# A change to a kernel

A Trainium2 kernel in raw Bass. Each change is traced through the code before it is run; then its result is given, and at the end why.

## The inputs

From the reference program:

~~~python
D_MODEL = 1024
BATCH = 1
SEQ = 1024
DEPTH = 1
DEC_BATCH = 8
DEC_SEQ = 4
PAST_LEN = 2048
PAGE_SIZE = 128
ATT_HEADS = 8
ATT_DH = 64
ATT_VD = 2 * ATT_DH
QK_WIDTH = ATT_HEADS * 2 * ATT_DH
ATT_WIDTH = ATT_HEADS * ATT_VD
ROPE_THETA = 10000.0
Q_BLOCK = 128
GM_GROUPS = 8
GM_CHUNK = 128
GM_WIDTH = 1024
GM_GC = GM_WIDTH // GM_GROUPS
SPLITS = (QK_WIDTH, 2 * QK_WIDTH, 2 * QK_WIDTH + ATT_WIDTH, 2 * QK_WIDTH + ATT_WIDTH + 2 * GM_WIDTH)
IN_WIDTH = SPLITS[-1] + 2 * D_MODEL
PEER_HEADS = 8
PEER_NKEYS = 128
PEER_EXPERTS = PEER_NKEYS * PEER_NKEYS
PEER_DKEY = 256
PEER_DHALF = PEER_DKEY // 2
PEER_TOPK = 16
PEER_TOK_BLOCK = 256
EPS = 1e-6
kernel_name = "hybrid_diffattn_gmlp_peer_step"
~~~

The reference program's inputs, by name, type and shape:

~~~text
x_prompt: float32 [1, 1024, 1024]
x_sample: float32 [8, 4, 1024]
cache_k: float32 [1, 160, 128, 8, 2, 64]
cache_v: float32 [1, 160, 128, 8, 128]
page_table: int32 [8, 16]
c_prompt: float32 [1, 1024]
c_sample: float32 [8, 1024]
w_ada: float32 [1, 1024, 6144]
b_ada: float32 [1, 6144]
norm1_g: float32 [1, 1024]
w_in: float32 [1, 1024, 7168]
q_norm_g: float32 [1, 64]
k_norm_g: float32 [1, 64]
lambda_q1: float32 [1, 64]
lambda_k1: float32 [1, 64]
lambda_q2: float32 [1, 64]
lambda_k2: float32 [1, 64]
subln_g: float32 [1, 128]
gm_v_norm_g: float32 [1, 128]
gm_ws: float32 [1, 8, 128, 128]
gm_bs: float32 [1, 8, 128]
w_att_out: float32 [1, 1024, 1024]
w_gm_out: float32 [1, 1024, 1024]
w_out: float32 [1, 1024, 1024]
norm2_g: float32 [1, 1024]
peer_w_q: float32 [1, 1024, 2048]
peer_subkeys: float32 [1, 8, 2, 128, 128]
peer_u: float32 [1, 16384, 1024]
peer_v: float32 [1, 16384, 1024]
~~~

## The kernel

This version passes the check below. Parts that the changes do not touch are left out, as marked.

~~~python
from contextlib import ExitStack
import concourse.bass as bass
from concourse import mybir
F32 = mybir.dt.float32
F32R = mybir.dt.float32r
U32 = mybir.dt.uint32
I32 = mybir.dt.int32
ALU = mybir.AluOpType
ACT = mybir.ActivationFunctionType
AX = mybir.AxisListType
P = 128
D = 1024
KD = D // P
NP = 1024
PT = NP // P
NSEQ, NDEC = 8, 4
NS = NSEQ * NDEC
NT = NP + NS
# ... lines 19 to 21 left out
H, DH, VD = 8, 64, 128
# ... lines 23 to 29 left out
PH, NKEYS, TOPK = 8, 128, 16
SLOTS = PH * TOPK
# ... lines 32 to 43 left out
def front_phase(nc, g):
# ... lines 45 to 52 left out
    NM = CB // DH
    NG = CB // P
    BLOCKS = (4, 0, 5, 1, 10, 2, 8, 3, 11, 6, 9, 7, 12, 13)
    with ExitStack() as ctx:
# ... lines 57 to 71 left out
        ss = sb("z_sumsq", [P, NM])
# ... lines 73 to 102 left out
        s_id, s_mp, s_sq, s_sqrt, s_rec, s_xn, s_h, s_ht, s_htc = [
# ... lines 104 to 130 left out
        with nc.Block() as block:
# ... lines 132 to 285 left out
            def _(act):
# ... lines 287 to 314 left out
                def evacuate(n):
# ... lines 316 to 319 left out
                    if kind in ("rope", "gate_v"):
# ... lines 321 to 325 left out
                        nc.scalar.activation(sd[0:r, 0:m], ss[0:r, 0:m], ACT.Sqrt, bias=eps[0:r, :], scale=scale).then_inc(s_std, 1)
# ... lines 327 to 358 left out
            def _(dve):
# ... lines 360 to 372 left out
                def mod_rows(q):
# ... lines 374 to 380 left out
                    if q != 1:
                        half = slice(64, 128) if q == 0 else slice(0, 64)
                        dve.wait_ge(s_mod, q + 1)
                        nc.vector.scalar_tensor_tensor(out=mod[half, :], in0=mod[half, :], scalar=1.0, in1=gain[half, :],
# ... lines 385 to 393 left out
                for t in range(TILES):
# ... lines 395 to 399 left out
                    nc.vector.reciprocal(rstd[0:r, t % 2, :], ms[0:r, t % 2, :]).then_inc(s_rec, 1)
                    dve.wait_ge(s_rec, t + 1)
# ... lines 402 to 410 left out
                for m in range(2):
                    for c, lo, other in ((0, 0, 0), (0, hd, hd), (1, 0, hd), (1, hd, 0)):
                        table = cs[:, 0:PT, m, c, lo:lo + hd]
                        last = nc.vector.tensor_tensor(table, table, gains[:, m, other:other + hd].unsqueeze(1).broadcast_to([P, PT, hd]), ALU.mult)
                        table = cs[0:NS, PT, m, c, lo:lo + hd]
# ... lines 416 to 423 left out
                def step(kind, gain, t, j, raw, before):
# ... lines 425 to 432 left out
                    nc.vector.tensor_reduce(ss[0:r, 0:m], q3, AX.X, ALU.add).then_inc(s_ss, 1)
# ... lines 434 to 442 left out
                    else:
# ... lines 444 to 447 left out
                        for lo, other in ((0, hd), (hd, 0)):
                            sn = cs[0:r, t, gain, 1, lo:lo + hd].unsqueeze(1).broadcast_to([r, m, hd])
                            link(nc.vector.tensor_tensor(b3[:, :, lo:lo + hd], z3[:, :, other:other + hd], sn, ALU.mult))
# ... lines 451 to 469 left out
def every(kind, p):
    n = {"att": lambda: att_steps(p), "mix": lambda: MIX_STEPS + (EARLY_STEPS if p in FUSED else 0), "satt": lambda: SATT_STEPS}[kind]()
    return [(kind, p, k) for k in range(n)]
# ... lines 473 to 480 left out
def timetable(parts):
# ... lines 482 to 485 left out
    for tick, steps in ticks.items():
        for n in range(TICK * len(steps)):
            slots.setdefault(TICK * tick + n // len(steps), []).append(steps[n // TICK] + (n % TICK,))
    return ticks, slots
def tail_phase(nc, g):
    HP = 2 * PH
    LOWEST = -3.4e38
    RU = RV = 8
    CH = 16
    QS = P // NS
    KS = SLOTS // QS
    GP4 = 4
    NU = [SLOTS] * PT + [KS]
    NV = [P] * PT + [NS]
    U0 = [sum(NU[:t]) for t in range(TILES + 1)]
    V0 = [sum(NV[:t]) for t in range(TILES + 1)]
    WCH = [n // CH for n in NU]
    W0 = [sum(WCH[:t]) for t in range(TILES + 1)]
    S0, S1 = 36, 84
    WQ = 4
    HB = CB // P
    WR = 3
    NW = 20
    KP, VP = 4, 6
    SBANKS = 3
    KR = 2
    TPT = P // TICK
    MIXED = att_steps(0) + 33
    MAIN = every("att", 0) + every("mix", 0)
    FRONT = spread(MAIN[0:MIXED], every("satt", 0)) + MAIN[MIXED:]
    BACK = ((every("mix", 1), 0, 41),
# ... lines 517 to 523 stand in the diff
        return GROUPS_ATT[p]
    def head_no(p, h):
        return p * H + h
    def step_no(p, n):
        return H * sum(len(GROUPS_ATT[x]) for x in range(p)) + n
    def rounds(t):
        return -(-(t + 1) // HB)
    def units(kind, p, k):
        out = []
        if kind == "att":
            L, N = len(tiles_of(p)), H * len(tiles_of(p))
            tile = lambda n: tiles_of(p)[n % L]
            if 0 <= k - 4 < N:
                out += [("d", p, k - 4, c) for c in range(rounds(tile(k - 4)))]
            if 0 <= k - 5 < N:
                out += [("o", p, k - 5)]
            if k % L == 0 and k // L < H:
                out += [("k", p, k // L, c) for c in range(rounds(tiles_of(p)[-1]))] + [("q", p, k // L)]
            if 0 <= k - 1 < N:
                out += [("s", p, k - 1, m, c) for m in range(2) for c in range(rounds(tile(k - 1)))]
        if kind == "mix":
# ... lines 545 to 558 left out
        if kind == "satt":
            if k == 1:
                out += [("sq",)]
            if 0 <= k - 2 < 4 * NSEQ:
                out += [("ss", k - 2)] + ([("sn", (k - 2) // 4)] if (k - 2) % 4 == 3 else [])
# ... lines 564 to 569 left out
    for step in FRONT + [step for steps, _, _ in BACK for step in steps]:
# ... lines 571 to 609 left out
    with ExitStack() as ctx:
# ... lines 611 to 613 left out
        prob_sample = [sb(n, [P, HP * NKEYS + NDEC]) for n in ("scores", "scores_rest")]
        rest = prob_sample[1][:, 0:HP * NKEYS].rearrange("p (n c) -> p n c", c=NKEYS)
        top = sb("half_top", [P, HP, TOPK])
        topi, topf = sb("half_top_i", [P, HP, TOPK], U32), sb("half_top_f", [P, HP, TOPK])
        best, besti = sb("best", [P, PH, TOPK]), sb("best_i", [P, PH, TOPK], U32)
        part, partf = sb("best_part", [P, 2, SLOTS], U32), sb("best_part_f", [P, 2, SLOTS])
        key = sb("best_key", [P, 2, SLOTS])
        first, total, rec = sb("best_first", [P, PH]), sb("gate_sum", [P, PH]), sb("gate_rec", [P, PH])
        gate = sb("gates", [P, 2, SLOTS])
        idxf, idx = sb("experts_f", [P, SLOTS]), sb("experts", [P, 2, SLOTS], U32)
# ... lines 624 to 628 left out
        a, ge, w = sb("a_now", [P, SLOTS]), sb("gelu_now", [P, SLOTS]), sb("w_now", [P, SLOTS])
# ... lines 630 to 654 left out
        A, B, M, U, V, wr, kr, qTs, sc_odd = arena(
            ("turned_a", [P, KD, QB]), ("turned_b", [P, KD, QB]), ("mixed", [P, 2, D]), ("u_then_b", [P, 2, D]),
            ("v_then_a", [P, 2, D]), ("weights", [P, WR, KD, QB]), ("subkeys", [P, KR, 2, NKEYS]),
            ("queryT", [P, 2, QB]), ("scores_odd", [P, HP * NKEYS]))
        def scores_of(f):
            return prob_sample[0][:, 0:HP * NKEYS] if f % 2 == 0 else sc_odd[:]
# ... lines 661 to 699 left out
        s_fh, s_exh = g.sem("f_first_half"), g.sem("f_first_half_gate_exp")
        FH_BEST, FH_DIFFERENCE, FH_PART, FH_FLOAT, FH_EXPERTS_F, FH_EXPERTS, FH_SUM, FH_REC, FH_GATES = 1, 2, 4, 5, 6, 7, 8, 9, 10
        s_h = [g.sem(f"f_h2_rows{n}") for n in range(2)]
        s_ta, s_mr, s_tb, s_ti, s_tf, s_cand, s_ba, s_bm, s_bb, s_bi, s_b0, s_df, s_ex, s_part, s_pf, s_hot, s_pick, s_key2, s_idf, s_idx = [
            g.sem("f_" + n) for n in ("top_a", "top_removed", "top_b", "top_index", "top_float", "candidates", "best_a", "best_removed",
                                      "best_b", "best_index", "best_first", "gate_difference", "gate_exp", "part", "part_float", "onehot",
                                      "picked", "keys", "experts_float", "experts")]
        s_sum, s_rec, s_gate, s_it, s_itc, s_pk = [
# ... lines 708 to 729 left out
        with nc.Block() as block:
            @block.sync
            def _(sp):
# ... lines 733 to 741 left out
                def qk_load(p, h):
                    n, tl = head_no(p, h), tiles_of(p)
                    k = tl[-1] + 1
                    if h == 0 and p > 0:
                        sp.wait_ge(s_xst, 16 * 2 * tiles_of(p)[0])
                        filled(sp, ("S", tiles_of(p)[0] // 2 - 1, PH - 1))
# ... lines 748 to 759 left out
                def att(p, k):
# ... lines 761 to 772 left out
                    if k >= 7 and (k - 7) % L == L - 1 and h < H:
                        n = head_no(p, h)
                        taken(sp, ("o", p, h * L + L - 1))
                        sp.dma_start(g.att[tl[0] * P:(tl[-1] + 1) * P, h * P:(h + 1) * P].rearrange("(t p) c -> p t c", p=P),
# ... lines 777 to 790 left out
                def mix(m, k):
                    tl = PAIRS_MIX[m]
                    at = lambda a_, t, c=0: a_[t * P:t * P + rows(t), c:c + D]
                    if k == 0:
# ... lines 795 to 801 left out
                        if m > 0:
                            filled(sp, ("S", m - 1, PH - 1))
                        for i, t in enumerate(tl):
# ... lines 805 to 807 left out
                            sp.dma_start(M[0:r, i, :], at(g.att, t)).then_inc(s_ml[i], 16)
# ... lines 809 to 843 left out
                    if KR <= k - 24 < PH:
# ... lines 845 to 851 left out
                background = {"att": att, "mix": mix}
# ... lines 853 to 859 left out
                for kind, p, k in FRONT:
                    if kind != "satt":
                        background[kind](p, k)
                    if (kind, k) == ("mix", 33):
# ... lines 864 to 889 left out
                                             g.mod[1 + 2 * j + n:2 + 2 * j + n, cols].broadcast_to([NDEC, D])).then_inc(s_g2, 16)
                for t in range(TILES):
                    for tick in range(TPT if t < PT else 0):
                        for kind, p, k in AT_TICK.get(t * TPT + tick, ()):
                            background[kind](p, k)
                        if tick == (21 if t in LATE else 2) and 1 <= t < PT:
                            sp.wait_ge(s_u, U0[t])
                            load_h2(t + 1)
                        if tick == 3 and t >= 2:
                            store_y(t - 2)
                        if tick == 6 and t >= 2:
                            next_x2(t - 2)
                store_y(PT - 2)
                next_x2(PT - 2)
                store_y(PT - 1)
                next_x2(PT - 1)
                store_y(PT)
                sp.wait_ge(s_st, 16 * (PT + GP4))
                sp.wait_ge(s_res, 16)
            @block.gpsimd
# ... lines 910 to 918 stand in the diff
                        pool.wait_ge(s_u, n + 1 - RU)
                    col = idx[:, t % 2, s:s + 1] if t < PT else idx_s[:, s:s + 1]
                    pool.indirect_dma_start(ur[:, slot, :], None, g.peer_u,
                                            bass.IndirectOffsetOnAxis(ap=col, axis=0)).then_inc(s_ur[slot], 16)
                def v_rows(t, i):
                    n, k = V0[t] + i, token(t, i)
                    if i == 0:
                        pool.wait_ge(s_itc, t + 1)
                    other, slot, lap, used = v_place(n)
                    if n == VLAST + RV:
                        filled(pool, ("S", len(PAIRS_MIX) - 1, PH - 1))
                        pool.wait_ge(s_xst, 16 * 2 * TILES)
                    if n >= RV and used:
                        pool.wait_ge(s_v, used)
                    pool.indirect_dma_start((vx if other else vr)[:, slot, :], None, g.peer_v,
                                            bass.IndirectOffsetOnAxis(ap=idxT[:, t % 3, k:k + 1], axis=0)).then_inc(
                                                (s_vx if other else s_vr)[slot], 16)
                nc.gpsimd.memset(eps[:], EPS).then_inc(s_eps, 1)
                nc.gpsimd.memset(wcol[:], 0.0).then_inc(s_zero, 1)
                def k_pair(n):
                    if n >= KP:
                        if (n - KP) % 2 == 0:
                            pool.wait_ge(s_kp, (n - KP) // 2 + 1)
                        else:
                            filled(pool, ("ss", (n - KP) // 2))
# ... lines 944 to 956 left out
                def satt(k):
# ... lines 958 to 977 left out
                    if k >= 14 and (k - 14) % 4 == 0 and (k - 14) // 4 < NSEQ:
                        s = (k - 14) // 4
                        taken(pool, ("so", 4 * s + 3))
                        for h in range(H):
                            row = 32 * (h % 4) + h * NDEC
                            pool.dma_start(g.att[NP + s * NDEC:NP + (s + 1) * NDEC, h * VD:(h + 1) * VD],
# ... lines 984 to 997 left out
            def _(pe):
# ... lines 999 to 1014 left out
                def scores(p, n):
# ... lines 1016 to 1022 left out
                    for c in range(rounds(t)):
# ... lines 1024 to 1026 left out
                        for m in range(2):
                            half = slice(m * DH, (m + 1) * DH)
                            last = nc.tensor.matmul(dst[m][:, 0:wd], qT[half, par, i * P:(i + 1) * P], kT[half, par, c * CB:c * CB + wd],
# ... lines 1030 to 1055 left out
                def att(p, k):
# ... lines 1057 to 1112 left out
                def half_scores(m, b):
                    taken(pe, ("W", m, 12 + b))
                    pe.wait_ge(s_kr[b % KR], 16 * (PH // KR * m + b // KR + 1))
# ... lines 1116 to 1122 left out
                def mix(m, k):
# ... lines 1124 to 1166 left out
                def satt(p, k):
# ... lines 1168 to 1176 left out
                    if 0 <= G < 4 * NSEQ:
# ... lines 1178 to 1180 left out
                        dst = open_bank(pe, ("ss", G))
                        for e in range(2):
# ... lines 1183 to 1191 left out
                            else:
                                fills(last, ("ss", G))
# ... lines 1194 to 1238 left out
                background = {"att": att, "mix": mix, "satt": satt}
                for kind, p, k in FRONT:
                    background[kind](p, k)
                def turn_experts(f):
                    r = rows(f)
                    pe.wait_ge(s_idf, f + 1)
                    if f > 0:
                        pe.wait_ge(s_itc, f)
                    nc.tensor.transpose(ps_t[:, 0:r], idxf[0:r, :], ident[0:r, 0:r]).then_inc(s_it, 1)
# ... lines 1248 to 1253 left out
                    m = NV[t] // GP4
                    four = [v_place(V0[t] + i + j) for j in range(GP4)]
                    for other, slot, lap, _ in four:
                        pe.wait_ge((s_vx if other else s_vr)[slot], 16 * lap)
                    if i == 0 and t > 0:
                        pe.wait_ge(s_gy, t)
                    if i % NS == 0:
                        pe.wait_ge(s_wc, WQ * t + i // NS + 1)
                    r = i // GP4
                    at = (WQ * t + i // NS) % 2 * NS + r % (NS // GP4)
                    for b in range(0, D, CB):
                        for j in range(GP4):
                            base = (at + j * (NS // GP4)) * 32 + 31 - r
                            last = nc.tensor.matmul(ps_y[32 * j:32 * (j + 1), b:b + CB], wcol[:, base:base + 32],
                                                    (vx if four[j][0] else vr)[:, four[j][1], b:b + CB], start=r == 0, stop=r == m - 1)
                    last.then_inc(s_v, GP4)
                for b in range(SBANKS):
                    taken(pe, last_in[b])
                for t in range(TILES + 1):
                    nv = NV[t - 1] if t else 0
# ... lines 1274 to 1286 stand in the diff
                act.wait_ge(s_eps, 1)
                def copy(dst, src, unit):
                    takes(nc.scalar.activation(dst, src, ACT.Copy), unit)
                def att(p, k):
                    tl = tiles_of(p)
                    L, N = len(tl), H * len(tl)
                    if 0 <= k - 4 < N:
                        n = k - 4
                        t, par = tl[n % L], step_no(p, n) % 2
                        for c in range(rounds(t)):
                            filled(act, ("d", p, n, c))
                            if c == 0 and n >= 2:
                                filled(act, ("o", p, n - 2))
                            wd = min(CB, (t + 1) * P - c * CB)
                            copy(diffT[:, par, c * CB:c * CB + wd], bank(("d", p, n, c))[:, 0:wd], ("d", p, n, c))
                    if k % L == 0 and k // L < H:
                        h = k // L
                        par = head_no(p, h) % 2
                        for c in range(rounds(tl[-1])):
                            filled(act, ("k", p, h, c))
# ... lines 1307 to 1365 left out
                def mix(m, k):
# ... lines 1367 to 1407 left out
                    if 25 <= k < 33:
# ... lines 1409 to 1411 left out
                        if b == 0 and m > 0:
                            act.wait_ge(s_idf, tl[-1] - 1)
# ... lines 1414 to 1419 left out
                def satt(p, k):
# ... lines 1421 to 1424 left out
                    if 0 <= G < 4 * NSEQ:
                        s = G // 4
                        filled(act, ("ss", G))
                        if G % 4 == 0 and s >= 2:
                            filled(act, ("sb", s - 2))
                        copy(sprob[s % 2][:, (G % 4) * CB:(G % 4 + 1) * CB], bank(("ss", G)), ("ss", G))
                    if k >= 6 and (k - 6) % 4 == 0 and (k - 6) // 4 < NSEQ:
                        s = (k - 6) // 4
                        act.wait_ge(s_snb, s + 1)
                        nc.scalar.activation(sprob[s % 2][:], sprob[s % 2][:], ACT.Exp, bias=snb[:, s % 2:s % 2 + 1], scale=SCALE,
                                             accum_out=sse[:, s % 2:s % 2 + 1]).then_inc(s_se, 1)
                    if k >= 8 and k % 4 == 0 and (k - 8) // 4 < NSEQ:
                        s = (k - 8) // 4
                        filled(act, ("sa", s))
                        if s >= 2:
                            filled(act, ("so", 4 * (s - 2) + 3))
                        copy(saT[:, s % 2, 0:NPAGES, :], bank(("sa", s)).rearrange("p (n c) -> p n c", c=32), ("sa", s))
                        filled(act, ("sb", s))
                        copy(saT[0:NDEC, s % 2, NPAGES, :], bank(("sb", s))[0:NDEC, 0:32], ("sb", s))
                background = {"att": att, "mix": mix, "satt": satt}
                for kind, p, k in FRONT:
                    background[kind](p, k)
                def gate_exp(f):
# ... lines 1448 to 1456 stand in the diff
                    act.wait_ge(s_u, U0[t] + (c + 1) * CH)
                    nc.scalar.activation(ge[:, cols], a[:, cols], ACT.Gelu).then_inc(s_ge, 1)
                def added(n):
                    return V0[n // WQ] + (n % WQ + 1) * NS
                def columns(t, part):
                    n = WQ * t + part
                    per = NS // GP4
                    dst = wcol[:, n % 2 * NS * 32:(n % 2 + 1) * NS * 32].rearrange("p (n c) -> p n c", c=32)[:, :, 31]
                    if n >= 2:
                        act.wait_ge(s_v, added(n - 2))
                    if t < PT:
                        if n == 0:
                            act.wait_ge(s_zero, 1)
                        if part == 0:
                            act.wait_ge(s_wt, t + 1)
                        nc.scalar.activation(dst.rearrange("p (j r) -> p j r", j=GP4),
                                             ps_t[:, P:2 * P].rearrange("p (j r) -> p j r", j=GP4)[:, :, part * per:(part + 1) * per],
                                             ACT.Copy).then_inc(s_wc, 1)
# ... lines 1475 to 1485 stand in the diff
                            background[kind](p, k)
                        if t and tick in (0, 1, 9, 17):
                            part = (0, 1, 9, 17).index(tick)
                            if part * NS < NV[t - 1]:
                                columns(t - 1, part)
                        if t < PT and tick % 4 == 3:
# ... lines 1492 to 1498 stand in the diff
                a8, b8 = slice(0, 8), slice(8, 16)
                dve.wait_ge(s_c, NCONST)
                nc.vector.tensor_tensor(wsT[:], wsT[:], lower.unsqueeze(1).broadcast_to([P, GROUPS, P]), ALU.mult).then_inc(s_gm, 1)
                nc.vector.tensor_tensor(wsT_s[:], wsT_s[:], lower[0:NS, 0:NS].unsqueeze(1).broadcast_to([NS, GROUPS, NS]),
                                        ALU.mult).then_inc(s_gms, 1)
                nc.vector.tensor_scalar(again[:], again[:], 1.0 - LAMBDA_INIT, None, ALU.mult).then_inc(s_again, 1)
                nc.vector.scalar_tensor_tensor(out=sgn[:, 2:3], in0=sgn[:, 0:1], scalar=g.lam[:, 0:1], in1=sgn[:, 1:2],
                                               op0=ALU.mult, op1=ALU.subtract).then_inc(s_sgn, 1)
                nc.vector.memset(qsel[:], 0.0).then_inc(s_qz, 1)
                dve.wait_ge(s_again, 1)
                dve.wait_ge(s_sgn, 1)
                dve.wait_ge(s_qz, 1)
                def bias(p, n, m):
                    t, b = tiles_of(p)[n % len(tiles_of(p))], step_no(p, n) % 2
                    for c in range(rounds(t)):
                        filled(dve, ("s", p, n, m, c))
                        wd = min(CB, (t + 1) * P - c * CB)
                        nc.vector.tensor_reduce(nmax[:, b, m, c:c + 1], bank(("s", p, n, m, c))[:, 0:wd], AX.X, ALU.max,
                                                negate=True).then_inc(s_nm, 1)
# ... lines 1518 to 1553 left out
                def att(p, k, quarter):
# ... lines 1555 to 1609 left out
                def block_step(m, j, quarter):
# ... lines 1611 to 1617 left out
                    if quarter < 2:
# ... lines 1619 to 1625 left out
                        elif j < 8:
# ... lines 1627 to 1636 left out
                    elif j >= 4:
# ... lines 1638 to 1672 left out
                def mix(m, k, quarter):
# ... lines 1674 to 1692 left out
                def prepare(s):
                    for m in range(2):
                        half = slice(m * DH, (m + 1) * DH)
                        for hh in range(2):
                            last = nc.vector.tensor_copy(qsel[half, s % 2, 4 * hh:4 * hh + 4, 8 * hh + 4 * m:8 * hh + 4 * m + NDEC],
                                                         qkT[half, 0, 4 * hh:4 * hh + 4, s * NDEC:(s + 1) * NDEC])
                    last.then_inc(s_qs, 1)
                def satt(p, k, quarter):
# ... lines 1701 to 1705 left out
                    if k >= 6 and (k - 6) % 4 == 0 and (k - 6) // 4 < NSEQ:
# ... lines 1707 to 1711 left out
                        if quarter == 1:
                            taken(dve, ("sn", s))
                            for grp in range(4):
                                taken(dve, ("ss", 4 * s + grp))
# ... lines 1716 to 1737 left out
                background = {"att": att, "mix": mix, "satt": satt}
# ... lines 1739 to 1742 left out
                def halves_even(f, j, lo=0, hi=HP):
# ... lines 1744 to 1748 left out
                    if lo <= j - 1 < hi:
                        dve.wait_ge(s_ta, f * HP + j)
                        nc.vector.match_replace(out=rest[0:r, j - 1, :], in_to_replace=top[0:r, j - 1, a8],
                                                in_values=sc[0:r, j - 1, :], imm_value=LOWEST).then_inc(s_mr, 1)
                def halves_odd(f, j, lo=0, hi=HP):
                    r, sc = rows(f), by_half(f)
                    if lo <= j - 2 < hi:
                        dve.wait_ge(s_mr, f * HP + j - 1)
                        nc.vector.max(top[0:r, j - 2, b8], rest[0:r, j - 2, :]).then_inc(s_tb, 1)
                        nc.vector.max_index(topi[0:r, j - 2, a8], top[0:r, j - 2, a8], sc[0:r, j - 2, :]).then_inc(s_ti, 1)
                    if lo <= j - 3 < hi:
                        dve.wait_ge(s_tb, f * HP + j - 2)
                        nc.vector.max_index(topi[0:r, j - 3, b8], top[0:r, j - 3, b8], rest[0:r, j - 3, :]).then_inc(s_ti, 1)
                def floats(f, lo, hi):
                    r = rows(f)
                    dve.wait_ge(s_ti, f * 2 * HP + 2 * hi)
                    nc.vector.tensor_copy(topf[0:r, lo:hi], topi[0:r, lo:hi]).then_inc(s_tf, 1)
                    dve.wait_ge(s_tb, f * HP + hi)
                def candidates(f, half):
                    r = rows(f)
                    hs = slice(half * PH // 2, (half + 1) * PH // 2)
                    both = top[0:r].rearrange("p (h m) k -> p h m k", m=2)
                    cand = scores_of(f)[0:r].rearrange("p (h a b) -> p h a b", h=PH, a=TOPK)
                    n = PH // 2
                    nc.vector.tensor_tensor(cand[:, hs], both[:, hs, 0, :].unsqueeze(3).broadcast_to([r, n, TOPK, TOPK]),
                                            both[:, hs, 1, :].unsqueeze(2).broadcast_to([r, n, TOPK, TOPK]), ALU.add).then_inc(s_cand, 1)
                def sums_even(f, j, lo=0, hi=PH):
# ... lines 1776 to 1778 left out
                    if j < hi:
                        dve.wait_ge(s_cand, 2 * f + 1 + j // (PH // 2))
                        nc.vector.max(best[0:r, j, a8], cf[:, j, :]).then_inc(s_ba, 1)
                    if lo <= j - 1 < hi:
                        dve.wait_ge(s_ba, f * PH + j)
                        nc.vector.match_replace(out=rf[:, j - 1, :], in_to_replace=best[0:r, j - 1, a8],
                                                in_values=cf[:, j - 1, :], imm_value=LOWEST).then_inc(s_bm, 1)
                def sums_odd(f, j, lo=0, hi=PH):
# ... lines 1787 to 1789 left out
                    if lo <= j - 2 < hi:
                        dve.wait_ge(s_bm, f * PH + j - 1)
                        nc.vector.max(best[0:r, j - 2, b8], rf[:, j - 2, :]).then_inc(s_bb, 1)
                        nc.vector.max_index(besti[0:r, j - 2, a8], best[0:r, j - 2, a8], cf[:, j - 2, :]).then_inc(s_bi, 1)
                    if lo <= j - 3 < hi:
                        dve.wait_ge(s_bb, f * PH + j - 2)
                        nc.vector.max_index(besti[0:r, j - 3, b8], best[0:r, j - 3, b8], rf[:, j - 3, :]).then_inc(s_bi, 1)
                def difference(f):
                    r = rows(f)
                    dve.wait_ge(s_bi, (f + 1) * 2 * PH)
                    nc.vector.tensor_copy(first[0:r, :], best[0:r, :, 0]).then_inc(s_b0, 1)
                    dve.wait_ge(s_b0, f + 1)
                    nc.vector.tensor_tensor(best[0:r], best[0:r], first[0:r, :].unsqueeze(2).broadcast_to([r, PH, TOPK]),
                                            ALU.subtract).then_inc(s_df, 1)
                def places(f, i):
                    r = rows(f)
                    bi = besti[0:r].rearrange("p h k -> p (h k)")
                    if i == 0:
                        nc.vector.tensor_scalar(part[0:r, 0, :], bi, 4, None, ALU.logical_shift_right).then_inc(s_part, 1)
                        nc.vector.tensor_scalar(part[0:r, 1, :], bi, TOPK - 1, None, ALU.bitwise_and).then_inc(s_part, 1)
                    else:
                        dve.wait_ge(s_part, 2 * f + 2)
                        nc.vector.tensor_copy(partf[0:r], part[0:r]).then_inc(s_pf, 1)
                def pick(f, m, stage, half, n):
                    r = rows(f)
                    hs, ss = slice(half * PH // 2, (half + 1) * PH // 2), slice(half * SLOTS // 2, (half + 1) * SLOTS // 2)
                    tf = topf[0:r].rearrange("p (h m) k -> p h m k", m=2)
                    hot = scores_of(f)[0:r].rearrange("p (h a b) -> p h a b", h=PH, a=TOPK)
                    hot3 = scores_of(f)[0:r].rearrange("p (s b) -> p s b", b=TOPK)
                    flat = rest[0:r].rearrange("p n c -> p (n c)")
                    got = flat.rearrange("p (h a b) -> p h a b", h=PH, a=TOPK)
                    got3 = flat.rearrange("p (s b) -> p s b", b=TOPK)
                    if stage == 0:
                        nc.vector.tensor_tensor(hot3[:, ss], partf[0:r, m, ss].unsqueeze(2).broadcast_to([r, SLOTS // 2, TOPK]),
                                                iota[0:r].unsqueeze(1).broadcast_to([r, SLOTS // 2, TOPK]), ALU.is_equal).then_inc(s_hot, 1)
                    if stage == 1:
                        dve.wait_ge(s_hot, n + 1)
                        nc.vector.tensor_tensor(got[:, hs], hot[:, hs], tf[:, hs, m, :].unsqueeze(2).broadcast_to([r, PH // 2, TOPK, TOPK]),
                                                ALU.mult).then_inc(s_pick, 1)
                    if stage == 2:
                        dve.wait_ge(s_pick, n + 1)
                        nc.vector.tensor_reduce(key[0:r, m, ss], got3[:, ss], AX.X, ALU.add).then_inc(s_key2, 1)
                def experts(f, i):
                    r = rows(f)
                    if i == 0:
                        dve.wait_ge(s_key2, 4 * f + 4)
                        dve.wait_ge(s_it, f)
                        nc.vector.scalar_tensor_tensor(out=idxf[0:r, :], in0=key[0:r, 0, :], scalar=float(NKEYS), in1=key[0:r, 1, :],
                                                       op0=ALU.mult, op1=ALU.add).then_inc(s_idf, 1)
                    else:
                        dve.wait_ge(s_idf, f + 1)
                        nc.vector.tensor_copy(idx[0:r, f % 2, :], idxf[0:r, :]).then_inc(s_idx, 1)
                def gates(f, i):
                    r = rows(f)
                    if i == 0:
                        dve.wait_ge(s_ex, f + 1)
                        nc.vector.tensor_reduce(total[0:r, :], best[0:r], AX.X, ALU.add).then_inc(s_sum, 1)
                        dve.wait_ge(s_sum, f + 1)
                        nc.vector.reciprocal(rec[0:r, :], total[0:r, :]).then_inc(s_rec, 1)
                    else:
                        dve.wait_ge(s_rec, f + 1)
                        nc.vector.tensor_tensor(gate[0:r, f % 2, :].rearrange("p (h k) -> p h k", h=PH), best[0:r],
                                                rec[0:r, :].unsqueeze(2).broadcast_to([r, PH, TOPK]), ALU.mult).then_inc(s_gate, 1)
                def select(f, i):
                    if i < 38:
                        (halves_even, halves_odd)[i % 2](f, i // 2)
                    elif i < 40:
                        if i == 38:
                            floats(f, 0, HP)
                        candidates(f, i - 38)
                    elif i < 62:
                        (sums_even, sums_odd)[i % 2](f, (i - 40) // 2)
                    elif i == 62:
                        difference(f)
                    elif i < 65:
                        places(f, i - 63)
                    elif i < 77:
                        i -= 65
                        if i == 0:
                            dve.wait_ge(s_pf, f + 1)
                        pick(f, i // 6, i // 2 % 3, i % 2, 2 * (2 * f + i // 6) + i % 2)
                    elif i < 79:
# ... lines 1872 to 1893 stand in the diff
                        bi = besti[:].rearrange("p h k -> p (h k)")[:, ss]
# ... lines 1895 to 1921 stand in the diff
                    r = rows(f)
                    dve.wait_ge(s_it, f + 1)
                    if f >= 3:
                        dve.wait_ge(s_v, V0[f - 2])
                    nc.vector.tensor_copy(idxT[:, f % 3, 0:r], ps_t[:, 0:r]).then_inc(s_itc, 1)
                def dot(t, s):
                    n = U0[t] + s
                    if s == 0:
                        dve.wait_ge(s_h[t % 2], 16 * (t // 2 + 1) + (16 * (QS - 1) if t == PT else 0))
                    slot = n % RU
                    dve.wait_ge(s_ur[slot], 16 * (n // RU + 1))
                    nc.vector.tensor_tensor_reduce(ur[:, slot, :], ur[:, slot, :], hrow[:, t % 2, :], 1.0, 0.0, ALU.mult, ALU.add,
                                                   a[:, s:s + 1]).then_inc(s_u, 1)
                def weights(t, c):
                    cols = slice(c * CH, (c + 1) * CH)
                    dve.wait_ge(s_ge, W0[t] + c + 1)
# ... lines 1938 to 1946 stand in the diff
                    dve.wait_ge(s_v, V0[t + 1])
                    dve.wait_ge(s_x, 16 * (t + 1) + (16 * (GP4 - 1) if t == PT else 0))
                    if t == PT:
                        dve.wait_ge(s_g2, 16 * NSEQ)
                    nc.vector.tensor_tensor(yg[:], ps_y[:], g2[:], ALU.mult).then_inc(s_gy, 1)
                    dve.wait_ge(s_gy, t + 1)
                    nc.vector.tensor_tensor(xy[:], yg[:], xy[:], ALU.add).then_inc(s_y, 1)
                def pack_sample():
                    dve.wait_ge(s_idx, TILES)
                    dve.wait_ge(s_gate, TILES)
                    for n in range(QS):
# ... lines 1958 to 1964 stand in the diff
                    for s in range(NU[t] if t <= PT else 0):
                        dot(t, s)
                        if s == 1 and t:
                            weights(t - 1, WCH[t - 1] - 1)
                        if s == (4 if t < PT else 1) and t >= 2:
# ... lines 1970 to 1989 stand in the diff
                nc.vector.transpose(w_sT[:], w[:, 0:KS]).then_inc(s_ws, 1)
                result(PT - 1)
                result(PT)
def build(nc, ins, outs):
    g = Shared()
    with ExitStack() as ctx:
        used = []
        def sem(name):
            used.append(nc.alloc_semaphore(name=name))
            return used[-1]
        def run(phase):
            phase(nc, g)
            nc.clear_and_free_semaphores(used)
            nc.all_engine_barrier()
            used.clear()
        g.sem = sem
        g.c_prompt = ins["c_prompt"]
        g.c_sample = ins["c_sample"]
        g.page_table = ins["page_table"]
        g.ident = ins["ident"]
# ... lines 2010 to 2046 left out
        g.att = nc.dram_tensor("scratch_att", [NT, D], F32, kind="Internal").ap()
# ... lines 2048 to 2083 left out
def kernel(**inputs):
# ... lines 2085 to 2091 left out
    named["peer_subkeysT"] = inputs["peer_subkeys"].reshape(PH, 2, NKEYS, P).transpose(0, 3, 1, 2)
# ... lines 2093 to 2115 left out
~~~

## The check

Each version is built for the chip and then run in the instruction-level simulator with its race detector on. The run must end, and the outputs must be finite and agree with the reference within bounds. A version can fail by a data race, a semaphore race, a deadlock, NaN or inf, wrong values, a read of memory that it has not written, or a refusal by the build. The simulator fills memory that was never written with NaN and refuses most reads of bytes that still belong to an earlier tile.

## Change 1, to the kernel above

~~~diff
--- before.py
+++ after.py
@@ -517,7 +517,8 @@
             (every("att", 1) + every("mix", 2), 41, 116),
             (every("mix", 3), 116, 168),
             (every("mix", 4), 168, 220))
-    LATE = (0, 3)
+    LATE = (3,)
+    HALVED = (0, 1)
     AT_TICK, AT_SLOT = timetable(BACK)
     GSTEP = [6, 7, 8, 9, 10, 11, 12, 13, 16, 17, 18, 19] + list(range(24, 32))
     def tiles_of(p):
@@ -910,9 +911,9 @@
             def _(pool):
                 def u_rows(t, s):
                     n = U0[t] + s
-                    if n == 0:
-                        pool.wait_ge(s_fh, FH_EXPERTS)
-                    elif s == (SLOTS // 2 if t == 0 else 0):
+                    if t in HALVED and s == 0:
+                        pool.wait_ge(s_fh, FH_GATES * t + FH_EXPERTS)
+                    elif s == (SLOTS // 2 if t in HALVED else 0):
                         pool.wait_ge(s_idx if t < PT else s_pk, t + 1 if t < PT else 2 * QS)
                     slot = n % RU
                     if n >= RU:
@@ -1274,13 +1275,13 @@
                     for tick in range(TPT):
                         for kind, p, k in AT_TICK.get(t * TPT + tick, ()) if t < PT else ():
                             background[kind](p, k)
-                        if t == 0 and tick == 20:
-                            turn_experts(0)
+                        if t in HALVED and tick == 20:
+                            turn_experts(t)
                         if tick == 0 and 1 <= t <= PT:
                             turn_weights(t - 1)
                         if tick * GP4 < nv:
                             add_rows(t - 1, tick * GP4)
-                    if t < PT:
+                    if t < PT and t + 1 not in HALVED:
                         turn_experts(t + 1)
             @block.scalar
             def _(act):
@@ -1448,9 +1449,9 @@
                     r = rows(f)
                     act.wait_ge(s_df, f + 1)
                     nc.scalar.activation(best[0:r], best[0:r], ACT.Exp).then_inc(s_ex, 1)
-                def first_gate_exp(half):
+                def half_gate_exp(f, half):
                     hs = slice(half * PH // 2, (half + 1) * PH // 2)
-                    act.wait_ge(*((s_fh, FH_DIFFERENCE), (s_df, 1))[half])
+                    act.wait_ge(*((s_fh, FH_GATES * f + FH_DIFFERENCE), (s_df, f + 1))[half])
                     nc.scalar.activation(best[:, hs], best[:, hs], ACT.Exp).then_inc((s_exh, s_ex)[half], 1)
                 def gelu(t, c):
                     cols = slice(c * CH, (c + 1) * CH)
@@ -1475,11 +1476,13 @@
                     else:
                         act.wait_ge(s_ws, 1)
                         nc.scalar.activation(dst, w_sT[:], ACT.Copy).then_inc(s_wc, 1)
-                first_gate_exp(0)
+                half_gate_exp(0, 0)
                 for t in range(TILES + 1):
                     for tick in range(TPT):
-                        if t == 0 and tick == 10:
-                            first_gate_exp(1)
+                        if t in HALVED and tick == 10:
+                            half_gate_exp(t, 1)
+                        if t + 1 in HALVED and tick == 30:
+                            half_gate_exp(t + 1, 0)
                         if t in LATE and tick == 29:
                             gate_exp(t + 1)
                         for kind, p, k in AT_TICK.get(t * TPT + tick, ()) if t < PT else ():
@@ -1492,7 +1495,7 @@
                             gelu(t, tick // 4)
                         if t == PT and tick in (18, 31):
                             gelu(t, (18, 31).index(tick))
-                        if t < PT and t not in LATE and tick == 25:
+                        if t < PT and t not in LATE and t + 1 not in HALVED and tick == 25:
                             gate_exp(t + 1)
             @block.vector
             def _(dve):
@@ -1872,22 +1875,23 @@
                         experts(f, i - 77)
                     elif i < 81:
                         gates(f, i - 79)
-                def select_first(half, i):
+                def select_half(f, half, i):
+                    fh = FH_GATES * f
                     hs, ss = slice(half * PH // 2, (half + 1) * PH // 2), slice(half * SLOTS // 2, (half + 1) * SLOTS // 2)
                     lo, h0, n = half * HP // 2, half * PH // 2, PH // 2
-                    if i == 0 and half == 0:
+                    if i == 0 and half == 0 and f == 0:
                         filled(dve, ("sb", NSEQ - 1))
                     if i < 22:
-                        (halves_even, halves_odd)[i % 2](0, lo + i // 2, lo, lo + HP // 2)
+                        (halves_even, halves_odd)[i % 2](f, lo + i // 2, lo, lo + HP // 2)
                     elif i == 22:
-                        floats(0, lo, lo + HP // 2)
-                        candidates(0, half)
+                        floats(f, lo, lo + HP // 2)
+                        candidates(f, half)
                     elif i < 37:
-                        (sums_even, sums_odd)[(i - 23) % 2](0, h0 + (i - 23) // 2, h0, h0 + n)
+                        (sums_even, sums_odd)[(i - 23) % 2](f, h0 + (i - 23) // 2, h0, h0 + n)
                     elif i == 37:
-                        dve.wait_ge(s_bi, 2 * (h0 + n))
+                        dve.wait_ge(s_bi, 2 * (PH * f + h0 + n))
                         nc.vector.tensor_copy(first[:, hs], best[:, hs, 0]).then_inc((s_fh, s_b0)[half], 1)
-                        dve.wait_ge(*((s_fh, FH_BEST), (s_b0, 1))[half])
+                        dve.wait_ge(*((s_fh, fh + FH_BEST), (s_b0, f + 1))[half])
                         nc.vector.tensor_tensor(best[:, hs], best[:, hs], first[:, hs].unsqueeze(2).broadcast_to([P, n, TOPK]),
                                                 ALU.subtract).then_inc((s_fh, s_df)[half], 1)
                     elif i == 38:
@@ -1895,27 +1899,29 @@
                         nc.vector.tensor_scalar(part[:, 0, ss], bi, 4, None, ALU.logical_shift_right).then_inc((s_fh, s_part)[half], 1)
                         nc.vector.tensor_scalar(part[:, 1, ss], bi, TOPK - 1, None, ALU.bitwise_and).then_inc((s_fh, s_part)[half], 1)
                     elif i == 39:
-                        dve.wait_ge(*((s_fh, FH_PART), (s_part, 2))[half])
+                        dve.wait_ge(*((s_fh, fh + FH_PART), (s_part, 2 * f + 2))[half])
                         nc.vector.tensor_copy(partf[:, :, ss], part[:, :, ss]).then_inc((s_fh, s_pf)[half], 1)
                     elif i < 46:
                         if i == 40:
-                            dve.wait_ge(*((s_fh, FH_FLOAT), (s_pf, 1))[half])
-                        pick(0, (i - 40) // 3, (i - 40) % 3, half, 2 * half + (i - 40) // 3)
+                            dve.wait_ge(*((s_fh, fh + FH_FLOAT), (s_pf, f + 1))[half])
+                        pick(f, (i - 40) // 3, (i - 40) % 3, half, 4 * f + 2 * half + (i - 40) // 3)
                     elif i == 46:
-                        dve.wait_ge(s_key2, 2 * half + 2)
+                        dve.wait_ge(s_key2, 4 * f + 2 * half + 2)
+                        if half == 0:
+                            dve.wait_ge(s_it, f)
                         nc.vector.scalar_tensor_tensor(out=idxf[:, ss], in0=key[:, 0, ss], scalar=float(NKEYS), in1=key[:, 1, ss],
                                                        op0=ALU.mult, op1=ALU.add).then_inc((s_fh, s_idf)[half], 1)
                     elif i == 47:
-                        dve.wait_ge(*((s_fh, FH_EXPERTS_F), (s_idf, 1))[half])
-                        nc.vector.tensor_copy(idx[:, 0, ss], idxf[:, ss]).then_inc((s_fh, s_idx)[half], 1)
+                        dve.wait_ge(*((s_fh, fh + FH_EXPERTS_F), (s_idf, f + 1))[half])
+                        nc.vector.tensor_copy(idx[:, f, ss], idxf[:, ss]).then_inc((s_fh, s_idx)[half], 1)
                     elif i == 48:
-                        dve.wait_ge((s_exh, s_ex)[half], 1)
+                        dve.wait_ge((s_exh, s_ex)[half], f + 1)
                         nc.vector.tensor_reduce(total[:, hs], best[:, hs], AX.X, ALU.add).then_inc((s_fh, s_sum)[half], 1)
-                        dve.wait_ge(*((s_fh, FH_SUM), (s_sum, 1))[half])
+                        dve.wait_ge(*((s_fh, fh + FH_SUM), (s_sum, f + 1))[half])
                         nc.vector.reciprocal(rec[:, hs], total[:, hs]).then_inc((s_fh, s_rec)[half], 1)
                     elif i == 49:
-                        dve.wait_ge(*((s_fh, FH_REC), (s_rec, 1))[half])
-                        nc.vector.tensor_tensor(gate[:, 0, ss].rearrange("p (h k) -> p h k", h=n), best[:, hs],
+                        dve.wait_ge(*((s_fh, fh + FH_REC), (s_rec, f + 1))[half])
+                        nc.vector.tensor_tensor(gate[:, f, ss].rearrange("p (h k) -> p h k", h=n), best[:, hs],
                                                 rec[:, hs].unsqueeze(2).broadcast_to([P, n, TOPK]), ALU.mult).then_inc((s_fh, s_gate)[half], 1)
                 STEPS = 81
                 def turned_experts(f):
@@ -1938,9 +1944,9 @@
                     if c == 0 and t > 0:
                         dve.wait_ge(s_wt, t)
                     gt = gate[:, t % 2, cols] if t < PT else gate_s[:, cols]
-                    if t == 0 and c == 0:
-                        dve.wait_ge(s_fh, FH_GATES)
-                    elif c == (WCH[0] // 2 if t == 0 else 0):
+                    if t in HALVED and c == 0:
+                        dve.wait_ge(s_fh, FH_GATES * (t + 1))
+                    elif c == (WCH[0] // 2 if t in HALVED else 0):
                         dve.wait_ge(s_gate if t < PT else s_pk, t + 1 if t < PT else 2 * QS)
                     nc.vector.tensor_tensor(w[:, cols], ge[:, cols], gt, ALU.mult).then_inc(s_w, 1)
                 def result(t):
@@ -1958,7 +1964,7 @@
                         nc.vector.tensor_copy(idx_s[n * NS:(n + 1) * NS, :], idx[0:NS, PT % 2, n * KS:(n + 1) * KS]).then_inc(s_pk, 1)
                         nc.vector.tensor_copy(gate_s[n * NS:(n + 1) * NS, :], gate[0:NS, PT % 2, n * KS:(n + 1) * KS]).then_inc(s_pk, 1)
                 for i in range(48):
-                    select_first(0, i)
+                    select_half(0, 0, i)
                 for t in range(TILES + 1):
                     if t == PT:
                         pack_sample()
@@ -1970,20 +1976,22 @@
                             result(t - 2)
                         if s % CH == 8 and s > CH:
                             weights(t, s // CH - 1)
-                        if t == 0 and s in (8, 9):
-                            select_first(0, 40 + s)
-                        if t == 0 and 2 <= s < 52:
-                            select_first(1, s - 2)
-                        if t == 0 and s == 83:
-                            turned_experts(0)
-                        if t < PT and t not in LATE and S0 <= s < S0 + STEPS:
+                        if t in HALVED and s in (8, 9):
+                            select_half(t, 0, 40 + s)
+                        if t in HALVED and 2 <= s < 52:
+                            select_half(t, 1, s - 2)
+                        if t in HALVED and s == 83:
+                            turned_experts(t)
+                        if t + 1 in HALVED and s >= S1 - 4:
+                            select_half(t + 1, 0, s - S1 + 4)
+                        if t < PT and t not in LATE and t + 1 not in HALVED and S0 <= s < S0 + STEPS:
                             select(t + 1, s - S0)
                         if t in LATE and S1 <= s:
                             for i in range(2 * (s - S1), min(2 * (s - S1) + 2, STEPS)):
                                 select(t + 1, i)
                         for kind, p, k, quarter in AT_SLOT.get(t * P + s, ()) if t < PT else ():
                             background[kind](p, k, quarter)
-                    if t < PT:
+                    if t < PT and t + 1 not in HALVED:
                         turned_experts(t + 1)
                 weights(PT, WCH[PT] - 1)
                 dve.wait_ge(s_w, W0[TILES])
~~~

### Trace

1. The diff in order.
 - Constants: `LATE` loses tile step 0, and `HALVED = (0, 1)` is new.
 - Pool `u_rows`: waits on `s_fh` (10t + 7) and then `s_idx` for t = 0, 1.
 - PE: `turn_experts(t)` at tick 20 for t = 0, 1. The call at the end of a t is skipped when t+1 = 1.
 - ACT: `half_gate_exp(f, half)` at t, tick 10 and at t = 0, tick 30. `gate_exp(1)` is gone.
 - DVE `select_half(f, half, i)`: semaphore thresholds scaled by f, `idx[:, f]`, `gate[:, f]`, and a new wait on `s_it`.
 - DVE `weights`: waits on `s_fh` and `s_gate`.
 - DVE loop: half 0 of tile 1 at s = 80..127 of t = 0; its steps 48 and 49 at s = 8, 9 of t = 1; half 1 at s = 2..51 of t = 1; `turned_experts(1)` at s = 83 of t = 1.

2. `s_fh` counts. Half 0 increments it at step 37 twice (1, 2), step 38 twice (4), 39 (5), 46 (6), 47 (7), 48 twice (8, 9) and 49 (10). That is 10 per tile, equal to `FH_GATES`. For f = 1 the values are 11..20. Tile 0 reaches 10 at t = 0, s = 9, before tile 1 starts at s = 80. Pool waits for 17 and `weights(1, 0)` for 20. Each threshold names one increment, all of them from DVE. The counting is sound.

3. Do the half-1 steps of tile 1 collide with `select(2, ...)`? Tile 2 now starts at t = 1, s = 36, while half 1 of tile 1 runs to s = 51.
 - Scores: tile 1 uses `sc_odd`, tile 2 uses `prob_sample[0]`. They are separate.
 - `top`, `topi`: tile 1's last reads are at step 22, s = 24, by `floats` and `candidates`. Tile 2's first `max` comes at s = 36.
 - `rest`: half-1 `pick` writes columns 1024..2047. Tile 2 at s = 36..51 is at i = 0..15, j ≤ 7, so its `match_replace` reaches rows 0..6, columns below 896. They are disjoint.
 - `best`: tile 2 first writes it at i = 40, s = 76, after step 49 at s = 51.
 - `topf`: written at i = 38, s = 74, after the last `pick` at s = 47.
 The overlap closes.

4. Pick indices for f = 1: n = 4, 5 for half 0 and 6, 7 for half 1. `s_hot` and `s_pick` stood at 4 after tile 0. Tile 2 uses 8 and up. `s_key2` waits are 6 and 8. Consistent.

5. `idxf` between tiles. Half 0 of tile 1 writes columns 0..63 at t = 0, s = 126 after `dve.wait_ge(s_it, f)` with f = 1. `turn_experts(0)` posts that at PE t = 0, tick 20. `experts(2, 0)` waits for `s_it` ≥ 2, posted at t = 1, tick 20. This closes on those waits.

6. ACT exponentials. `half_gate_exp(1, 0)` waits for `s_fh` ≥ 12, posted by step 37 at s = 117 (tick 29); the ACT call sits at tick 30. `half_gate_exp(1, 1)` waits for `s_df` ≥ 2, posted at t = 1, s = 39. `s_ex` becomes 2 for tile 1, and `gate_exp(2)` makes it 3. Counts agree.

7. Who else relied on the time at which tile 1's selection ended? `s_idf` is also waited on by the ACT `mix`: `if b == 0 and m > 0: act.wait_ge(s_idf, tl[-1] - 1)`. The pairing follows from `filled(sp, ("S", tiles_of(p)[0] // 2 - 1, PH - 1))`: tile t belongs to mix t // 2. So mix 1 has tiles 2 and 3, and the wait is for `s_idf` ≥ 2. It protects `sc_odd` and `prob_sample[0]`, read through tiles 1 and 0.

8. When does `s_idf` reach 2?
 - Before: `select(1, 77)` ran at s = 84 + 38 = 122 of t = 0, tick 30.
 - After: half 0's step 46 increments `s_fh`, not `s_idf`. The second increment of `s_idf` is half 1's step 46, at s = 48 of t = 1, global tick 44.

9. When does ACT meet the wait? `BACK` gives `(every("mix", 1), 0, 41)`, so all steps of mix 1 lie on ticks below 41. The block is `25 <= k < 33`, eight steps for `PH` = 8 heads, with b = 0 at its start, k = 25. The mix has at least 33 steps. The body of `spread` and `timetable` is partly left out. An even spread over 41 ticks puts k = 25 at about 25 · 41 / 33 = tick 31. That is t = 0, tick 31 at the latest or nearly so.

10. Can DVE reach t = 1, s = 48 while ACT sits there? In the ACT loop the background step stands before `gelu` of the same tick. With ACT held at tick 31, `gelu(0, 7)` is not issued. DVE at t = 1, s = 1 runs `weights(t - 1, WCH[t - 1] - 1)` = `weights(0, 7)`, whose line is `dve.wait_ge(s_ge, W0[t] + c + 1)`, here 8. `s_ge` stands at 7. DVE stops at s = 1, 47 slots before the increment.

11. Does a small shift in the timetable open the cycle? If k = 25 fell on tick 32 to 35, `gelu(1, 0)` (t = 1, tick 3, global 35) is behind it and `weights(1, 0)` at s = 24 stops DVE. Up to tick 39, `gelu(1, 1)` is behind it and `weights(1, 1)` at s = 40 stops DVE at the latest. Only a wait placed on tick 40 would escape, and seven more steps must follow it below tick 41. If it fell before tick 30, `half_gate_exp(1, 0)` is also behind it. ACT is a strict FIFO, so none of these later instructions passes the wait.

12. Can another engine post `s_idf`? The printed increments are in `experts` and in step 46, both on DVE. `experts(2, 0)` is later still. Nothing breaks the cycle.

13. Weighing: counts, halves of `rest` and the index buffers hold. The moved second increment of `s_idf` puts ACT's mix 1 wait ahead of the GELUs that DVE needs first. The forecast is a mutual wait of ACT and DVE around the start of t = 1, independent of timing. The exact tick rests on an even spread, but nearly every placement gives the same cycle.

Verdict before the run: it deadlocks (chance of passing: 6 in 100).

### Result

The version deadlocked.

~~~text
DeadlockException: Deadlock detected!
simulate(): machine quiescent with 49 timeline(s) still parked — deadlock:
  core 0 I-21108: parked on SemWait { wait: SyncWait { sync_type: semaphore, id: 220, ant_name: Some("g_w_columns"), wait_mode: sem_ge_imm, wait_value: Some(1), wait_reg: None }, receive_overhead_ns: 29 }
  core 0 I-28352: parked on SemWait { wait: SyncWait { sync_type: semaphore, id: 208, ant_name: Some("f_experts_float"), wait_mode: sem_ge_imm, wait_value: Some(2), wait_reg: None }, receive_overhead_ns: 4 }
  core 0 I-31367: parked on SemWait { wait: SyncWait { sync_type: semaphore, id: 229, ant_name: Some("g_u_rows1"), wait_mode: sem_ge_imm, wait_value: Some(288), wait_reg: None }, receive_overhead_ns: 7 }
[cut]
~~~

## Trying a fix

Steps 7 to 9 found it: `f_experts_float` at 2 is ACT's mix 1 wait. `g_w_columns` at 1 is PE before `columns(0, 0)`; `g_u_rows1` at 288 is DVE's `dot(1, 9)`. Mix 1's score copies must follow step 46, and tile 2's selection must follow them.

~~~diff
--- before.py
+++ after.py
@@ -514,9 +514,10 @@
     MAIN = every("att", 0) + every("mix", 0)
     FRONT = spread(MAIN[0:MIXED], every("satt", 0)) + MAIN[MIXED:]
-    BACK = ((every("mix", 1), 0, 41),
-            (every("att", 1) + every("mix", 2), 41, 116),
+    BACK = ((every("mix", 1)[:25], 0, 45),
+            (every("mix", 1)[25:], 45, 52),
+            (every("att", 1) + every("mix", 2), 52, 116),
             (every("mix", 3), 116, 168),
             (every("mix", 4), 168, 220))
-    LATE = (3,)
+    LATE = (1, 3)
     HALVED = (0, 1)
     AT_TICK, AT_SLOT = timetable(BACK)
~~~

The guarded copies start no earlier than tick 45, after the increment on tick 44 and after the GELUs and columns that DVE, PE and Pool need to reach it. They end by tick 52; `LATE` starts tile 2 and its `load_h2` on tick 53. Step order and bank order stay. The risk is a left-out line tied to the old ticks, or `timetable` refusing the denser placement; both look unlikely. Chance of passing: 82 in 100.

The patched version passed the check.

The run confirms that moving ACT's wait behind the increment, together with moving tile 2's selection behind the score copies, removes the deadlock; the patched version was not run on a chip. The patch cures the fault and keeps both halved tiles. It gives up tile 2's selection from s = 36 and holds mix 1's last steps to tick 45. "They end by tick 52" rests on the left-out `timetable`. The splits at 45 and 52 and the change to `LATE` were not tested separately.

## Why change 1 failed

A wait that an in-order queue meets early is safe only if the increment can be reached without anything queued behind it. `f_experts_float` ≥ 2 guards the score buffers. Before the change `select(1, 77)` posted it on tick 30, ahead of ACT's wait. After it, step 46 posts it at t = 1, s = 48, but ACT, held on tick 32, cannot issue `columns(0, 0)`. Without that PE does not add rows, and the row that `dot(1, 9)` needs does not arrive, likely because Pool waits on `s_v`. The cycle is in the program's own waits, and the Trainium skill's page "Debugging Trainium Hangs" lists unsatisfiable waits as a cause, so a chip would hang too.

The trace in hindsight. Steps 7 and 8 decided it: the guarded `s_idf` ≥ 2 and its move from s = 122 to t = 1, s = 48 are right.

Step 3, "The overlap closes", is false. It compares the shared buffers but not the source of tile 2's scores: ACT copies them behind its wait for the increment at s = 48, while tile 2's selection needs them from s = 36.

Step 9, "tick 31 at the latest or nearly so", is slightly off: `gelu(0, 7)` on tick 31 was issued and `columns(0, 0)` on tick 32 was not, so the wait fell on tick 32. The estimate took b = 0 as step 25 of 33, but mix 1 is in `FUSED`, where it is step 39 of 49.

Step 10, "DVE stops at s = 1", is false: it stopped at s = 9, on row 137. `s_ge` had reached 8, not 7.

Step 11, "`weights(1, 0)` at s = 24 stops DVE", is false for tick 32: the missing row stops it at s = 9. "Only a wait placed on tick 40 would escape" is false too: tile 2's selection at s = 36 would still need scores copied after the increment at s = 48. Step 13's "ahead of the GELUs that DVE needs first" misses that route, through `columns(0, 0)`, PE and, likely, Pool's wait on `s_v`.

The result settles that ACT's wait came too early. The early start of tile 2's selection was a second fault behind it, which the run did not reach and which `LATE = (1, 3)` removes. The patched version passed, so no further fault showed in the check.

To carry over. When a change moves a semaphore increment later, find every wait on that semaphore in other engines' timetables, then follow what each waiting in-order queue still holds back, including slot refills through PE and Pool, to see whether the incrementing engine can still reach its line.
